# A change to a kernel

A Trainium2 kernel in raw Bass. Each change is traced through the code before it is run; then its result is given, and at the end why.

## The inputs

From the reference program:

~~~python
D_MODEL = 1024
BATCH = 1
SEQ = 512
DEPTH = 1
CTX_LEN = 256
GRID_W = 64
N_MIXERS = 2
EPS = 1e-6
N_MOD = 6
HG_EXPAND = 128
HG_HEADS = D_MODEL // HG_EXPAND
HG_DV = D_MODEL // HG_HEADS
HG_CHUNK = 64
N_HG_PROJ = 5
POOL_WINDOWS = (2, 4, 8, 16)
POOL_GROUPS = len(POOL_WINDOWS)
POOL_GDIM = D_MODEL // POOL_GROUPS
N_EXPERTS = 16
N_EXPERT_GROUPS = 4
EXPERTS_PER_GROUP = N_EXPERTS // N_EXPERT_GROUPS
TOP_K = 2
D_EXPERT = 256
DEPTH_2 = 2
CHUNK = 64
N_CONV_LAYERS = (DEPTH_2 + 1) // 2
N_GDN_LAYERS = DEPTH_2 // 2
CONV_WIDTH = 3
GDN_HEADS = 8
GDN_HEAD_DIM = D_MODEL // GDN_HEADS
GDN_QK_DIM = GDN_HEADS * GDN_HEAD_DIM
GDN_V_DIM = GDN_HEADS * GDN_HEAD_DIM
GDN_CONV_WIDTH = 4
GDN_IN_DIM = 2 * GDN_QK_DIM + 2 * GDN_V_DIM + 2 * GDN_HEADS
N_GROUPS = 8
EXPERTS_PER_GROUP_2 = 8
N_EXPERTS_2 = N_GROUPS * EXPERTS_PER_GROUP_2
D_EXPERT_2 = D_MODEL // 4
D_SHARED = D_MODEL // 2
MOE_BLOCK = 128
NORM_EPS = 1e-6
_drawn_inputs = setup_inputs
def setup_inputs(seed=0):
    out = dict(first_inputs(seed))
    for name, value in second_inputs(seed + 1).items():
        if name != "x":
            out[name + "_2"] = value
    return out
def setup_inputs(seed=0):
    import zlib
    import numpy as np
    out = dict(_drawn_inputs(seed))
    spreads = {}
    factors = {'ctx': 27.267,
     'c_ctx': 6.793,
     'hg_lb_bwd': 2.975,
     'gdn_norm_w_2': 14.11,
     'moe_group_b_2': 5.052,
     'moe_expert_b_2': 5.57,
     'hg_lb_fwd': 4.157}
    for name, (base, spread) in spreads.items():
        noise = np.random.default_rng([zlib.crc32(name.encode()), seed]).standard_normal(out[name].shape)
        drawn = base * np.exp(spread * noise) if base else spread * noise
        out[name] = __import__('jax').numpy.asarray(drawn.astype(out[name].dtype))
    for name, factor in factors.items():
        out[name] = (out[name] * factor).astype(out[name].dtype)
    return out
~~~

## The kernel

This version passes the check below. Parts that the changes do not touch are left out, as marked.

~~~python
F = 1024
NTOK = 512
NCTX = 256
EPS = 1e-6
class Dry:
    def __getattr__(self, name):
        return lambda *a, **k: self
    def __enter__(self):
        return self
    def __exit__(self, *a):
        return False
    def __gt__(self, other):
        return self
class Line:
    def __init__(self, name, sem, marks):
        self.name, self.sem, self.marks = name, sem, marks
    def begin(self, e):
        self.e, self.n, self.passed = e, 0, {}
    def mark(self, *label):
        self.n += 1
        if label:
            self.marks[label] = (self.sem, self.n)
        return self.sem, 1
    def here(self):
        return (self.sem, self.n)
    def end(self, name):
        self.marks["end", name, self.name] = self.here()
    def wait_ge(self, *marks):
        for m in marks:
            if m is not None and m[1] > self.passed.get(m[0], 0):
                self.e.wait_ge(m[0], m[1])
                self.passed[m[0]] = m[1]
    def skip(self, before):
        if before:
            self.e.wait_ge(self.sem, before)
        if self.n > before:
            self.e.sem_inc(self.sem, self.n - before)
class Arrive:
    def __init__(self, sem, marks):
        self.sem, self.marks, self.n = sem, marks, 0
    def next(self, *label):
        self.n += 1
        if label:
            self.marks[label] = (self.sem, 16 * self.n)
        return self.sem, 16
    def skip(self, e, before):
        if before:
            e.wait_ge(self.sem, 16 * before)
        if self.n > before:
            e.sem_inc(self.sem, 16 * (self.n - before))
class Turn:
    def __init__(self, which, held):
        self.which, self.held, self.n = list(which), held, 0
    def take(self, done):
        i = self.which[self.n % len(self.which)]
        self.n += 1
        before, self.held[i] = self.held.get(i), done
        return i, before
def program(nc, I, out):
# ... lines 60 to 73 left out
    def sem(name):
        return ctx.enter_context(nc.semaphore(name))
    RINGN = 8
    second = {}
    AR0 = RINGN * 2048
    for at_, n in ((2048, 2 * 2048), (6 * 2048 + 1024, 1024), (AR0 + 30976, 1024), (2 * 2048, 2 * 2048), (4 * 2048, 4 * 2048), (AR0 + 23040, 2048), (AR0 + 29184, 512), *((AR0 + o, 4096) for o in (6144, 8192, 12288, 16384, 18432, 20480, 27136)),
                   *((AR0 + o, 6144) for o in (0, 17408, 23552))):
# ... lines 81 to 83 left out
    ring = sb("ring", [128, RINGN * 2048])
# ... lines 85 to 120 left out
    marks, bank_of, slot_of, pair_of = {}, {}, {}, {}
    state = {}
    P, V, A, G = (Line(n, sem(n + "_done"), marks) for n in ("pe", "ve", "ac", "gp"))
    S = Line("sp", None, marks)
    d_ring = [sem(f"d_ring{i}") for i in range(8)]
    d_more = [sem(f"d_more{i}") for i in range(9)]
    names_of_loads = ("xc", "xl", "stage", "rows", "z0", "z1", "zq", "x", "wba", "x2", "router0", "router1", "router2",
# ... lines 128 to 133 stand in the diff
        if m is None and not state["dry"]:
            raise KeyError(label)
        return m
    def fresh(dry):
        state.clear()
        state["dry"] = dry
# ... lines 140 to 145 stand in the diff
        return state["d"][name]
    def banks(*which):
        return Turn(which, state["banks"])
    def slots(*which):
        return Turn(which, state["slots"])
    def meet(line, name):
        line.wait_ge(*(at("end", name, o) for o in ("pe", "ve", "ac", "gp") if o != line.name), line.here())
    def bank(*label):
        return PS[:, bank_of.get(label, 0), :]
    def take(turn, *label, done=None):
        bank_of[label], before = turn.take(done or ("ev", *label))
# ... lines 157 to 160 left out
        return P.e.matmul(o, l, r, start=st, stop=sp)
# ... lines 162 to 165 left out
    def tr(o, i):
        return P.e.transpose(o, i, ident[:, :])
    def act(o, i, f, *label, **kw):
        A.wait_ge(A.here())
        A.e.activation(o, i, f, **kw).then_inc(*A.mark(*label))
    def tables():
        A.e.preload_act_table_set("natural_log_exp_and_others")
    def tt(o, a, b, op, *label):
        V.wait_ge(V.here())
        V.e.tensor_tensor(o, a, b, op).then_inc(*V.mark(*label))
    def ts(o, a, s1, s2, op0, op1, *label):
        V.wait_ge(V.here())
# ... lines 178 to 181 left out
    def stt(o, a, s, b, op0, op1, *label):
        V.wait_ge(V.here())
        V.e.scalar_tensor_tensor(o, a, s, b, op0, op1).then_inc(*V.mark(*label))
    def red(o, a, op, *label):
        V.wait_ge(V.here())
        V.e.tensor_reduce(o, a, AX, op).then_inc(*V.mark(*label))
    def cp(o, a, *label):
        V.wait_ge(V.here())
        V.e.tensor_copy(o, a).then_inc(*V.mark(*label))
    def recip(o, a, *label):
        V.wait_ge(V.here())
        V.e.reciprocal(o, a).then_inc(*V.mark(*label))
    def gtt(o, a, b, op, *label):
        G.wait_ge(G.here())
        G.e.tensor_tensor(o, a, b, op).then_inc(*G.mark(*label))
    def gcp(o, a, *label):
        G.wait_ge(G.here())
        G.e.tensor_copy(o, a).then_inc(*G.mark(*label))
    def fill(o, v, *label):
        G.wait_ge(G.here())
        G.e.memset(o, v).then_inc(*G.mark(*label))
    def sel(o, i, pattern, base, cm, *label, op=ALU.is_ge, fillv=0.0):
        G.wait_ge(G.here())
        G.e.affine_select(out=o, in_=i, pattern=pattern, compare_op=op, fill=fillv,
                          base=base, channel_multiplier=cm).then_inc(*G.mark(*label))
    EXTRA = {8: 14336, 9: 4096, 10: 6144, 11: 29768, 12: 23040, 13: 27136, 14: 25088, 15: 14336, 16: 15360}
    def unit(*label, k=8, n=2048):
# ... lines 209 to 219 stand in the diff
        load(turn, src, 8, ("lo", *label), *label)
    def pair(*label):
        i = pair_of.get(label, 0)
        return [second[4 * 2048][:, (2 * i + j) * 2048:(2 * i + j + 1) * 2048].rearrange("p (k n) -> p k n", k=8) for j in range(2)]
    def high(done, *label):
        pair_of[label], before = state["pairs"]["turn"].take(done)
        A.wait_ge(at("ld", *label), at(*before) if before else None)
        act(pair(*label)[0], unit(*label), ACT.Copy, "hi", *label)
    def low(*label):
        hi, lo = pair(*label)
        V.wait_ge(at("ld", *label), at("hi", *label))
# ... lines 231 to 252 left out
    for name, src in (("gnorm", I["hg_gnorm"][0]), ("rb", I["router_b"]),
                      ("gb0", I["moe_group_b_2"][0]), ("eb0", I["moe_expert_b_2"][0]),
                      ("gb1", I["moe_group_b_2"][1]), ("eb1", I["moe_expert_b_2"][1]),
                      ("alog", I["gdn_a_log_2"][0]), ("dt", I["gdn_dt_bias_2"][0])):
# ... lines 257 to 270 left out
    xn_d = nc.dram_tensor("xn_d", (NTOK, F), f32, kind="Internal").ap()
# ... lines 272 to 280 left out
    def consts_gp():
# ... lines 282 to 305 left out
        G.wait_ge(G.here())
        G.e.iota(ioti, pattern=[[1, 128]], base=0, channel_multiplier=0).then_inc(*G.mark())
        gcp(iota[:, :], ioti)
        G.wait_ge(G.here())
        G.e.iota(ioti[:, 0:4], pattern=[[128, 4]], base=1, channel_multiplier=1).then_inc(*G.mark())
        gcp(tok1[:, :], ioti[:, 0:4])
        G.wait_ge(G.here())
        G.e.tensor_scalar(tile128[:, :], tok1[:, :], tok1[:, 0:1], None, ALU.subtract).then_inc(*G.mark())
        G.wait_ge(G.here())
        G.e.tensor_scalar(thr[:, 0:16], iota[:, 1:17], 32.0, None, ALU.mult).then_inc(*G.mark())
        G.wait_ge(G.here())
        G.e.tensor_scalar(thr[:, 16:24], iota[:, 1:9], 128.0, None, ALU.mult).then_inc(*G.mark("consts"))
    MODS = [(I["w_mod"][0], 0, 2, colA[:, BM:BM + 48], m1)]
# ... lines 319 to 322 left out
    def mod_pe(n):
        which = MODS[n // 24][1]
        w, g, r = unit("mod", n, k=2), n // 4, n % 4
        b = PS[:, 3, 0:256]
        P.wait_ge(at("ld", "mod", n), at("crep"), at("ev", "mod", g - 1) if r == 0 and g else None)
# ... lines 328 to 342 left out
    def mod_ve(g):
        _, _, nv, bias, dest = MODS[g // 6]
# ... lines 345 to 351 left out
    def first_sp():
        S.e.dma_start(xc, I["ctx"][0].rearrange("(t p) d -> p t d", p=128)).then_inc(*D("xc").next("ld", "xc"))
        S.e.dma_start(xl, I["x"][0].rearrange("(t p) d -> p t d", p=128)).then_inc(*D("xl").next("ld", "xl"))
        S.wait_ge(at("stage0"))
        for j, r, src in STAGED:
            S.e.dma_start(stage[r:r + src.shape[0], j, :], src).then_inc(*D("stage").next("ld", "stage"))
        turn = slots(*range(8))
        for n in range(8):
            mod_sp(n, turn)
        for o, src in ROWS:
            S.e.dma_start(o, src.partition_broadcast(128)).then_inc(*D("rows").next("ld", "rows"))
    def first_pe():
        turn = state["all"] = banks(0, 1, 2, 4, 5, 6, 7)
        b = take(turn, "cols")
        P.wait_ge(at("ident"), at("ld", "stage"))
# ... lines 367 to 382 left out
    def first_ve():
        V.e.memset(stage, 0.0).then_inc(*V.mark("stage0"))
        for o in crep:
            V.wait_ge(V.here())
# ... lines 387 to 402 left out
    def first_ac():
# ... lines 404 to 407 left out
        A.wait_ge(at("ld", "xc"), at("ld", "xl"), at("eps"))
# ... lines 409 to 426 left out
        turn = slots(0, 1)
        turn.n = 1
# ... lines 429 to 436 left out
        turn = state["all"]
# ... lines 438 to 451 left out
    def value_ve():
# ... lines 453 to 462 left out
        V.wait_ge(at("ld", "rows"))
# ... lines 464 to 501 left out
    def value_gp():
# ... lines 503 to 506 left out
        for ne, c_, p in ((16, 128, 128),):
            o = y_ds[ne][ne * c_:, :]
            G.e.dma_start(o.rearrange("(t p) d -> p t d", p=p), bc(zrow[0:p].unsqueeze(1), o.shape[0] // p, F)).then_inc(*D("zero").next("zero"))
# ... lines 510 to 535 left out
    def half_sp(key, h, done):
        c0 = {"q": 0, 0: 2 * F, 1: 3 * F}[key] + 128 * h
        S.wait_ge(at(*done))
        S.e.dma_start(hraw[key], w_in[:, c0:c0 + 128].rearrange("(k p) n -> p k n", p=128)).then_inc(*D(f"z{key}" if key != "q" else "zq").next("ld", "h", key, h))
# ... lines 540 to 549 left out
        turn = slots(0, 4)
# ... lines 551 to 588 left out
    def scores_pe(it):
        d, i_ = it % 2, it % 2
        turn = state["body"]
        ba, bb = take(turn, "kda", it), take(turn, "kdb", it)
# ... lines 593 to 631 left out
        for _ in proj_pe(0):
# ... lines 633 to 635 left out
        for _ in proj_pe(1):
# ... lines 637 to 661 left out
    def split_ac(key, it, slot):
        h = it // 2
        label = ("hq", h) if key == "q" else ("h", it)
# ... lines 665 to 668 left out
        A.wait_ge(at("ld", "h", key, h), at("ps", "z", it - 1) if key != "q" and it else None)
# ... lines 670 to 732 left out
        for _ in elem_ac(0):
# ... lines 734 to 759 left out
    def split_ve(key, it, slot):
        h = it // 2
        label = ("hq", h) if key == "q" else ("h", it)
        V.wait_ge(at("ld", "h", key, h), at("hi", *label))
# ... lines 764 to 769 left out
    def elem_ve(it):
# ... lines 771 to 784 left out
        V.wait_ge(V.here())
# ... lines 786 to 812 left out
    def scores_ve(it):
        d = it % 2
        V.wait_ge(at("ps", "sc", it), V.here())
# ... lines 816 to 821 left out
        before = None
# ... lines 823 to 848 left out
        for _ in elem_ve(0):
# ... lines 850 to 875 left out
    def elem_gp(it):
        G.wait_ge(at("y", it), at("ev", "zl", it), G.here())
# ... lines 878 to 902 left out
    def transposed2_ac(dst, name, ab_=None, full=None):
        for k in range(9):
# ... lines 905 to 907 left out
            if k:
                j = k - 1
                A.wait_ge(at("ps", name, j), at("ev", name, j) if full is not None else None)
# ... lines 911 to 963 left out
    def gate_sp():
        turn = slots(0, 1)
# ... lines 966 to 968 left out
        S.wait_ge(at("ps", "g", 3, 1))
        S.e.dma_start(x, I["x"][0].rearrange("(t p) d -> p t d", p=128)).then_inc(*D("x").next("ld", "x"))
        turn = slots(2, 3, 0)
# ... lines 972 to 983 left out
        turn = state["all"]
# ... lines 985 to 1001 left out
    def gate_ve():
# ... lines 1003 to 1025 left out
        V.wait_ge(at("ld", "x"), at("ev", "g1row", 1))
# ... lines 1027 to 1061 left out
    def gate_gp():
# ... lines 1063 to 1065 left out
        G.wait_ge(G.here())
        for i, a in enumerate((ABS1[:, 32:48], abn[0][1], abn[1][1])):
            G.e.dma_start(ab_d[i].rearrange("s (k p) -> p s k", p=128), a.rearrange("p (s k) -> p s k", k=8),
                          allow_slow_non_contiguous=True).then_inc(*D("ab_d").next("ab_d"))
        G.wait_ge(at("ab_d"))
        for i, a in enumerate(abm):
            G.e.dma_start(a.rearrange("p (s k) -> p s k", k=8), ab_d[i].rearrange("s (p k) -> p s k", p=128),
                          allow_slow_non_contiguous=True).then_inc(*D("abp").next("ld", "abp"))
    XN, H2T = view(4096, 4, F), view(8192, 8, 512)
    RT0 = 12288
    XG = [view(16384 + 1024 * i, F) for i in range(3)]
# ... lines 1077 to 1089 left out
        act(DIAG, src, ACT.Square, accum_out=rs[:, c:c + 1])
# ... lines 1091 to 1180 left out
            h2T_ac(m, t)
    class Moe:
        def __init__(self, i, before, NE, ab_, weights, shared, gate_col, router):
            self.i, self.before, self.NE, self.ab, self.weights, self.shared = i, before, NE, ab_, weights, shared
            self.gate_col, self.router = gate_col, router
            self.G_, self.C, self.NTH, self.NOV = (1, 128, 3, 7) if i == 0 else (4, 32, 15, 32)
            self.W = self.C
# ... lines 1188 to 1193 stand in the diff
            self.place = RT0
            self.wr = wrt[:, 0:8 * self.NR].rearrange("p (k n) -> p k n", n=self.NR)
            self.hs2 = [slice(self.W * h, self.W * h + self.W) for h in range(self.G_)]
            tmp, NB, NOV = self.tmp, self.NB, self.NOV
            self.R = self.G_ * self.C
            ng, eg = (4, 4) if i == 0 else (8, 8)
            self.eg = eg
# ... lines 1201 to 1203 left out
            self.es, self.o1, self.c1 = (tmp(4, eg) for _ in range(3))
# ... lines 1205 to 1231 left out
    MO = [Moe(0, "h", 16, abm[0], (I["moe_w_gate"][0], I["moe_w_up"][0], I["moe_w_down"][0]), None, m1[:, 40:48, 0], [I["router_w"]])]
    for i in range(2):
        MO.append(Moe(i + 1, "cg"[i], 64, abm[i + 1], (I["moe_w_gate_2"][i], I["moe_w_up_2"][i], I["moe_w_down_2"][i]),
                      (I["shared_w_gate_2"][i], I["shared_w_up_2"][i], I["shared_w_down_2"][i]), gts[i][1],
                      [I["moe_group_w_2"][i], I["moe_expert_w_2"][i], I["shared_gate_w_2"][i]]))
    def maybe(line, cond, body, *arrivals):
        n0, passed, a0 = line.n, dict(line.passed), [a.n for a in arrivals]
        with line.e.If(cond):
            body()
        with line.e.Else():
            line.skip(n0)
# ... lines 1243 to 1248 stand in the diff
    def overflow(m, line, count, body, *arrivals):
        def rest(j):
            body(m.NS + j)
            if j + 1 < m.NV:
                maybe(line, count > m.G_ * (j + 1), lambda: rest(j + 1), *arrivals)
        j0 = m.NP - m.NS
        maybe(line, count > m.G_ * j0, lambda: rest(j0), *arrivals)
    def router_sp(m):
        if m.i:
            S.wait_ge(at("ps", "L", m.i - 1))
        c = 0
        for src in m.router:
            n = src.shape[1]
            S.e.dma_start(m.wr[:, :, c:c + n], src.rearrange("(p k) n -> p k n", p=128), allow_slow_non_contiguous=True).then_inc(*D(f"router{m.i}").next("router", m.i))
            c += n
    def moe_load(m, turn, n, ws, hs_=None):
        if n >= m.NS:
            extra_load(m, turn, n, ws)
            return
        for w in ws:
            for h in hs_ or range(m.G_):
                load(turn, m.weights[w][m.G_ * n + h].rearrange("(p k) n -> p k n", p=128), (8, 8, 2)[w], done_with(m, n, w), "m", m.i, n, w, h)
    def extra_load(m, turn, n, ws):
        S.wait_ge(at("ei", m.i))
        for w in ws:
            src = None
            if not state["dry"]:
                e = S.e.value_load(m.eii[0:1, n - m.NS:n - m.NS + 1], min_val=0, max_val=m.NE - 1)
                src = m.weights[w][bass.ds(e, 1)].rearrange("a (p k) n -> p (a k) n", p=128)
# ... lines 1278 to 1285 stand in the diff
                wt, k = m.weights[w], (8, 8, 2)[w]
                def fetch():
                    src = None
# ... lines 1289 to 1299 stand in the diff
    def piece_sp(m, q):
        p, w, h = q // 4, q // 2 % 2, q % 2
        src = m.shared[w][:, 256 * p:256 * p + 256].rearrange("(p h k) n -> p h k n", h=2, k=4)[:, h]
        load(slots(15 + h), src, 4, ("ps", "sh", m.i, p, w, h), "sh", m.i, p, w, h, n=1024)
    def shared_down_sp(m, j):
        load(slots((11, 8)[j]), m.shared[2][256 * j:256 * j + 256, :].rearrange("(k p) n -> p k n", p=128), 2, ("ps", "sd", m.i, 3, 1), "sd", m.i, j)
    def expert_sp(m, turn, n, w, h):
        load(turn, m.weights[w][m.G_ * n + h].rearrange("(p k) n -> p k n", p=128), 8, done_with(m, n, w), "m", m.i, n, w, h)
    def begin_sp(m, turn):
        free = ("ps", "cv", 11, 1) if m.i == 1 else ("ps", "rc", 7, 1)
        state["slots"].update({12: free, 13: free, 14: ("sq2", m.before, 3), 15: m.after, 16: m.after, 9: None, 10: None})
# ... lines 1311 to 1318 left out
        S.wait_ge(at("xn_d", m.i), at("ps", "h2T", m.i, 3, 1))
# ... lines 1320 to 1326 left out
    def moe_sp(m, turn):
        if m.shared:
            begin_sp(m, turn)
        else:
            moe_load(m, turn, 0, (0, 1))
            moe_load(m, turn, 1, (0, 1))
        for n in range(m.NP):
            if m.shared and 2 <= n <= 5:
                piece_sp(m, n + 2)
            if m.shared and n in (6, 8):
                if n == 6:
                    state["slots"][11] = ("tokf2", m.i)
# ... lines 1339 to 1355 stand in the diff
        turn = state["units"]
# ... lines 1357 to 1363 stand in the diff
        b2 = take(turn, "gu", m.i, n, 0), take(turn, "gu", m.i, n, 1)
        P.wait_ge(at("ev", "ta", m.i, n), at("ev", "tb", m.i, n))
        for w, b in enumerate(b2):
            P.wait_ge(*(at("ld", "m", m.i, n, w, h) for h in range(m.G_)))
            us = [unit("m", m.i, n, w, h) for h in range(m.G_)]
            for k in range(8):
                for h in range(m.G_):
                    i = mm(b[m.hs2[h], 0:256], XGT[n % 2][:, k, m.C * h:m.C * h + m.W], us[h][:, k, :], k == 0, k == 7)
            i.then_inc(*P.mark("ps", "gu", m.i, n, w))
            if between and w == 0:
                next(between, None)
    def hidden_pe(m, n):
        b = take(state["units"], "hid", m.i, n)
        P.wait_ge(at("ev", "gu", m.i, n, 1))
        for f in range(2):
            i = tr(b[:, f * 128:(f + 1) * 128], AA[n % 2][:, f * 128:(f + 1) * 128])
        i.then_inc(*P.mark("ps", "hid", m.i, n))
    def down_pe(m, n):
        turn = state["units"]
        b2 = take(turn, "down", m.i, n, 0), take(turn, "down", m.i, n, 1)
        P.wait_ge(at("ev", "hid", m.i, n), *(at("ld", "m", m.i, n, 2, h) for h in range(m.G_)))
        us = [unit("m", m.i, n, 2, h, k=2) for h in range(m.G_)]
        for f, b in enumerate(b2):
            for k in range(2):
                for h in range(m.G_):
                    i = mm(b[m.hs2[h], :], AT[n % 2][:, k, m.hs2[h]], us[h][:, k, f * 512:(f + 1) * 512], k == 0, k == 1)
        i.then_inc(*P.mark("ps", "down", m.i, n))
    def combine_pe(m, n):
        P.wait_ge(at("W", m.i, n), at("ev", "down", m.i, n, 1))
        for t in range(4):
            for f in range(2):
                b = take(state["units"], "cm", m.i, n, t, f)
                for j in range(2):
                    i = mm(b, WT[:, 128 * t:128 * t + 128], YP[j][:, 512 * f:512 * f + 512], j == 0, j == 1)
                i.then_inc(*P.mark("ps", "cm", m.i, n, t, f))
    def shared_pe(m):
        turn = state["side"]
        for p in range(2):
            for w in range(2):
                b2 = [take(turn, "sh", m.i, p, w, f) for f in range(2)]
                for h in range(2):
                    u = unit("sh", m.i, p, w, h, k=4, n=1024)
                    P.wait_ge(at("ld", "sh", m.i, p, w, h))
# ... lines 1407 to 1413 left out
        for t in range(4):
            for n in range(2):
                b = take(turn, "sd", m.i, t, n)
                P.wait_ge(at("ld", "sd", m.i, 0), at("ld", "sd", m.i, 1), at("ev", "sh", m.i, 1, 1, 1))
# ... lines 1418 to 1422 left out
    def prep_pe(m):
        b = take(state["all"], "crow", m.i)
        P.wait_ge(at("bb", m.i), at("router", m.i))
# ... lines 1426 to 1428 left out
    def prep_ve(m, step):
        if step == 0:
            V.wait_ge(at("ld", "abp"))
# ... lines 1432 to 1458 left out
    def tokens_pe(m, name, n0, n1):
        b = take(state["units"], name, m.i, done=({"tok": "idx", "tok2": "idx2"}[name] if m.i == 0 else {"tok": "tokf", "tok2": "tokf2"}[name], m.i))
        o = b[0:m.R, 0:n1 - n0]
        op3, _, obp, obt = one_hots(m, n1 - n0)
# ... lines 1463 to 1474 left out
    def moe_pe(m):
# ... lines 1476 to 1486 left out
        logits_pe(m, 3).then_inc(*P.mark("ps", "L", m.i))
        more = shared_pe(m) if m.shared else iter(())
        next(more, None)
        positions_pe(m)
        next(more, None)
        tokens_pe(m, "tok", 0, m.NS)
# ... lines 1493 to 1498 stand in the diff
            for _ in range(side_steps(n) - early):
# ... lines 1500 to 1515 stand in the diff
                    shares_pe(m, "share2", m.NV)
            if n == m.row_at:
# ... lines 1518 to 1549 stand in the diff
            for f in range(2):
                V.wait_ge(at("ps", "down", m.i, n), at("hi", "y", m.i, n, f))
                stt(YP[1][:, 512 * f:512 * f + 512], bank("down", m.i, n, f), m.ws[:, n:n + 1], YP[0][:, 512 * f:512 * f + 512].bitcast(f32),
                    ALU.mult, ALU.subtract, "ev", "down", m.i, n, f)
            return
# ... lines 1555 to 1561 stand in the diff
            for f in range(2):
                o, b = XN[:, t, 512 * f:512 * f + 512], bank("cm", m.i, n, t, f)
                V.wait_ge(at("ps", "cm", m.i, n, t, f))
                if n:
                    tt(o, b, o, ALU.add, "ev", "cm", m.i, n, t, f)
                else:
                    cp(o, b, "ev", "cm", m.i, n, t, f)
# ... lines 1569 to 1584 left out
        for _ in range(n):
# ... lines 1586 to 1600 left out
    def unit_of(m):
# ... lines 1602 to 1606 left out
        V.wait_ge(V.here())
        V.e.tensor_single_scalar(hi, hi, m.G_ - 1, ALU.bitwise_and).then_inc(*V.mark())
# ... lines 1609 to 1612 left out
    def unit_hots(m, n0, n1, *label):
        n = n1 - n0
        _, oba, obp, obt = one_hots(m, n)
# ... lines 1616 to 1643 left out
    def route_ve(m):
# ... lines 1645 to 1666 left out
        V.wait_ge(V.here())
# ... lines 1668 to 1686 left out
        V.wait_ge(V.here())
# ... lines 1688 to 1693 left out
    def gates_of_ve(m, step):
        if m.i == 0:
            if step == 1:
                cand = RTX[:, 1024:1024 + 128].rearrange("p (t n e) -> p t n e", n=2, e=16)
                V.wait_ge(V.here())
# ... lines 1699 to 1717 left out
    def more_places_ve(m, step):
        NE, NTH, NOV = m.NE, m.NTH, m.NOV
        if step == 0:
# ... lines 1721 to 1726 left out
            V.wait_ge(V.here())
# ... lines 1728 to 1732 left out
        elif step == 1:
            pp, ee, oo, bb, ff = m.pp, m.ee, m.oo, m.bb, m.ff
# ... lines 1735 to 1766 left out
    def moe_ve(m):
# ... lines 1768 to 1770 left out
        more = shared_ve(m) if m.shared else iter(())
        turn_ve(m, 0)
        gates_of_ve(m, 1)
        if m.shared:
            shares_ve(m, "share", m.NS)
            columns_ve(m, 0, m.NS)
# ... lines 1777 to 1818 stand in the diff
            V.wait_ge(at("a0", t))
            V.wait_ge(at("comb", m.i, 2 * t + 1))
            stt(XN[:, t, :], m.ybuf[2 * t + 1], m.w12[:, t, 1:2], XN[:, t, :], ALU.mult, ALU.add, "mix", m.i, t)
            tt(XN[:, t, :], XN[:, t, :], GROW, ALU.mult)
            tt(x[:, t, :], x[:, t, :], XN[:, t, :], ALU.add, "mix", m.i, t)
        def final(t):
            V.wait_ge(at("sq", "m0", t))
            stt(x[:, t, :], x[:, t, :], rs[:, t:t + 1], FROW, ALU.mult, ALU.mult, "x", "m0", t)
        V.wait_ge(at("ev", ("row", m.i), 1), at("ev", "frow", 1) if m.i == 0 else None)
        def after(t):
            post_ve(f"m{m.i}", t)
            if m.i == 1 and t == 3:
                norm_x_ve("m1", 1)
        tiles_ve(mix, final if m.i == 0 else after)
        if m.i == 1:
# ... lines 1834 to 1849 stand in the diff
        act(YB[n % 2][:, 512:1024], bank("down", m.i, n, 1), ACT.Copy, "ev", "down", m.i, n, 1)
        A.wait_ge(at("ev", "down", m.i, n, 0), A.here())
        A.e.dma_start(m.y_d[128 * n:128 * n + 128, :], YB[n % 2]).then_inc(*D(f"y{n % 2}").next("y", m.i, n))
    def shared_ac(m):
        for p in range(2):
            for j in range(8):
                if j == 3:
                    for f in range(2):
                        A.wait_ge(at("ps", "sh", m.i, p, 0, 1), at("ps", "gu", m.i, 0, 0))
                        act(SHA[:, 2 * p + f, :], bank("sh", m.i, p, 0, f), ACT.Silu, "ev", "sh", m.i, p, 0, f)
                yield
    def h2T_ac(m, t):
        A.wait_ge(at("xn", m.before, t))
        A.e.dma_start(xn_d[128 * t:128 * t + 128, :], XN[:, t, :]).then_inc(*D(f"xn_d{m.i}").next("xn_d", m.i))
        A.wait_ge(at("ps", "h2T", m.i, t, 1))
        act(H2T[:, 4:8, t * 128:(t + 1) * 128], bank("h2T", m.i, t, 1).rearrange("p (k s) -> p k s", s=128), ACT.Copy, "ev", "h2T", m.i, t, 1)
    def moe_ac(m):
        A.wait_ge(at("ld", "abp"))
# ... lines 1868 to 1870 left out
        else:
            A.wait_ge(at("ps", "L", m.i))
            for k in range(8):
                act(H2T[:, k, :], H2T[:, k, :], ACT.Identity, "h2", m.i, k, scale=m.ab[:, k:k + 1], bias=m.ab[:, 8 + k:9 + k])
            A.wait_ge(at("v2", m.i))
            act(m.gl, m.gl, ACT.Exp)
            act(m.sgate, m.sgate, ACT.Exp, scale=-1.0)
# ... lines 1878 to 1909 stand in the diff
            for t in range(4):
# ... lines 1911 to 1927 stand in the diff
        G.wait_ge(at(*m.after))
        fill(m.M[:, 4:5], 0.0, "mz", m.i)
# ... lines 1930 to 1943 stand in the diff
        G.wait_ge(at("yi", m.i), at("y", m.i, m.NB - 2), at("y", m.i, m.NB - 1))
        for i in range(8):
            G.e.indirect_dma_start(
                out=m.ybuf[i], out_offset=None, in_=m.y_d, in_offset=bass.IndirectOffsetOnAxis(ap=m.yi[:, i // 2, i % 2:i % 2 + 1], axis=0),
                bounds_check=m.NY - 1, oob_is_err=False).then_inc(*state["comb"][i].next("comb", m.i, i))
    wc = I["conv_in_w_2"][0]
# ... lines 1950 to 1965 left out
        turn = slots(0, 1, 2, 3)
# ... lines 1967 to 1972 left out
        turn = state["all"]
# ... lines 1974 to 2022 left out
    def conv_ac():
        A.wait_ge(at("ps", "down", 0, MO[0].NB - 1))
# ... lines 2025 to 2072 left out
    baT, ba = tl(128), tl(4, 16)
# ... lines 2074 to 2097 left out
    def gates_first_pe():
        turn = state["all"]
# ... lines 2100 to 2104 left out
        P.wait_ge(at("ld", "wba"), at("wba0"))
# ... lines 2106 to 2109 left out
        i.then_inc(*P.mark("ps", "ba"))
    def gates_pe():
        turn = state["all"]
        yield
        b = take(turn, "bat")
        P.wait_ge(at("ev", "ba"))
        tr(b[:, 0:128], baT).then_inc(*P.mark("ps", "bat"))
        yield
        yield
        prep_pe(MO[2])
        b = take(turn, "gc")
        P.wait_ge(at("gg"))
        for x_, (m, src) in enumerate(((mf, gg), (b64, gg), (ident, beta))):
            o = b[:, 32 * x_:32 * x_ + 32].rearrange("p (t c i) -> p t c i", c=2, i=4)
            for c in range(2):
                for g, hv in enumerate(HV):
                    i = mm(o[hv, :, c, :], m[:, 64 * c:64 * c + 64], src[:, :, 4 * g:4 * g + 4], True, True)
# ... lines 2127 to 2133 stand in the diff
        transposed2_ve(hG, "hG", abn[1][0], hGf)
    def gates_ve():
        V.wait_ge(at("ps", "ba"))
        cp(baT, bank("ba")[:, 0:128], "ev", "ba")
        yield
        V.wait_ge(at("ps", "bat"))
        cp(ba, bank("bat")[:, 0:128].rearrange("p (t n) -> p t n", n=32)[:, :, 0:16], "ev", "bat")
        tt(gg, ba[:, :, 8:16], bc(ROWV["dt"].unsqueeze(1), 4, 8), ALU.add, "gg0")
# ... lines 2142 to 2164 left out
    def gates_first_ac():
        A.wait_ge(at("x", "m1", 3))
        A.e.dma_start(x_d.rearrange("(t p) d -> p t d", p=128), x).then_inc(*D("x_d").next("x_d"))
# ... lines 2168 to 2190 left out
        for _ in range(12):
# ... lines 2192 to 2194 left out
        for _ in range(8):
            next(N, None)
            next(U)
        for _ in N:
# ... lines 2199 to 2208 left out
        for _ in U:
            pass
    def heads_sp():
        for j, (s, h) in enumerate(GW):
            S.wait_ge(at("lo", "gw", j - 2) if j > 1 else at(*state["slots"][0]))
            c0 = F * s + 128 * h
            S.e.dma_start(graw[j % 2], wi[:, c0:c0 + 128].rearrange("(k p) n -> p k n", p=128)).then_inc(*D(f"z{j % 2}").next("ld", "gw", j))
# ... lines 2216 to 2259 left out
        turn, T = state["sol"], Ts[i % 2]
        bk2, bq = take(turn, "kk", i), take(turn, "qk", i)
        P.wait_ge(*(at("made", m, i) for m in range(4)))
        for b, s, label in ((bk2, 1, "kk"), (bq, 0, "qk")):
# ... lines 2264 to 2328 left out
    def low_unit(j):
        hi, lo = gparts[j % 2]
        V.wait_ge(at("ld", "gw", j), at("hi", "gw", j))
# ... lines 2332 to 2420 left out
    def high_unit(j):
        A.wait_ge(at("ld", "gw", j), at("ps", "pre", j - 2) if j > 1 else at(*state["before gdn"][j]))
# ... lines 2423 to 2565 left out
        turn = state["all"] = banks(4, 5, 6, 7, 0, 1, 2, 3)
# ... lines 2567 to 2598 left out
    def chunks_ve():
# ... lines 2600 to 2635 left out
        V.wait_ge(at("ld", "x2"))
# ... lines 2637 to 2671 left out
    def gdn_sp():
        S.e.dma_start(WBA[:, :, 0:16], wi[:, 4096:4112].rearrange("(k p) n -> p k n", p=128), allow_slow_non_contiguous=True).then_inc(*D("wba").next("ld", "wba"))
# ... lines 2674 to 2678 left out
        S.wait_ge(*(at("end", "heads", o) for o in ("pe", "ve", "ac", "gp")))
        state["slots"][3] = None
        turn = slots(3, 0)
        for u in range(1, 4):
            load2(turn, cols_of(w_out, 256 * u), "go", u)
        S.wait_ge(at("lo", "oT2", 1, 3))
        S.e.dma_start(x, x_d.rearrange("(t p) d -> p t d", p=128)).then_inc(*D("x2").next("ld", "x2"))
# ... lines 2686 to 2725 left out
    def scalar(e):
# ... lines 2727 to 2738 left out
        e.wait_ge(d_sem["out"], 16 * D("out").n)
# ... lines 2740 to 2783 left out
~~~

## The check

Each version is built for the chip and then run in the instruction-level simulator with its race detector on. The run must end, and the outputs must be finite and agree with the reference within bounds. A version can fail by a data race, a semaphore race, a deadlock, NaN or inf, wrong values, a read of memory that it has not written, or a refusal by the build. The simulator fills memory that was never written with NaN and refuses most reads of bytes that still belong to an earlier tile.

## Change 1, to the kernel above

~~~diff
--- before.py
+++ after.py
@@ -128,6 +128,7 @@
                       "xn_d0", "xn_d1", "xn_d2", "y0", "y1", "xg0", "xg1", "xg2", "x_d", "out", "zero", "ab_d", "abp")
     d_sem = {n: sem("d_" + n) for n in names_of_loads}
     d_comb = [sem(f"d_comb{i}") for i in range(8)]
+    d_more_w = [[sem(f"d_more_w{j}_{i}") for i in range(8)] for j in range(2)]
     d_over = [[sem(f"d_over{j}_{i}") for i in range(n)] for j, n in enumerate((7, 8, 8))]
     def at(*label):
         m = marks.get(label)
@@ -140,6 +141,7 @@
         state["slots"], state["banks"], state["pairs"] = {}, {}, {}
         state["ring"] = {i: Arrive(s, marks) for i, s in enumerate(d_ring + d_more)}
         state["d"] = {n: Arrive(s, marks) for n, s in d_sem.items()}
+        state["further"] = [{i: Arrive(s, marks) for i, s in enumerate(row)} for row in d_more_w]
         state["comb"] = [Arrive(s, marks) for s in d_comb]
         state["over"] = [[Arrive(s, marks) for s in row] for row in d_over]
     def D(name):
@@ -209,11 +211,11 @@
         s = slot_of.get(label, 0)
         a = ring[:, s * 2048:s * 2048 + n] if s < RINGN else view(EXTRA[s], n)
         return a.rearrange("p (k n) -> p k n", k=k)
-    def load(turn, src, k, done, *label, n=2048):
+    def load(turn, src, k, done, *label, n=2048, arrive=None):
         slot_of[label], before = turn.take(done)
         if before:
             S.wait_ge(at(*before))
-        S.e.dma_start(unit(*label, k=k, n=n), src).then_inc(*state["ring"][slot_of[label]].next("ld", *label))
+        S.e.dma_start(unit(*label, k=k, n=n), src).then_inc(*(arrive or state["ring"])[slot_of[label]].next("ld", *label))
     def cols_of(w, c0):
         return w[:, c0:c0 + 256].rearrange("(k p) n -> p k n", p=128)
     def load2(turn, src, *label):
@@ -1188,6 +1190,8 @@
             self.NS, self.NV = NE // self.G_, self.NOV // self.G_
             self.NB = self.NS + self.NV
             self.NP = self.NS + (0 if i else 2)
+            self.K = 9 if i else None
+            self.order = [*range(10), *range(self.NS, self.NB), *range(10, self.NS)] if i else [*range(self.NB)]
             self.y_d, self.NY = y_ds.get(NE), (NE + self.NOV) * self.C
             self.th = thr[:, 16:16 + self.NTH] if self.G_ == 1 else thr[:, 0:self.NTH]
             self.NR = 16 if i == 0 else 73
@@ -1243,6 +1247,9 @@
             for a, b in zip(arrivals, a0):
                 a.skip(line.e, b)
         line.passed = passed
+    def ago(m, n, d):
+        at_ = m.order.index(n)
+        return m.order[at_ - d] if at_ >= d else None
     def count_of(m, line):
         line.wait_ge(at("ei", m.i))
         return line.e.value_load(m.nvi[0:1, 0:1], min_val=0, max_val=m.NOV)
@@ -1278,8 +1285,8 @@
             load(turn, src, (8, 8, 2)[w], done_with(m, n, w), "m", m.i, n, w, 0)
     def done_with(m, n, w):
         return ("ps", "down", m.i, n) if w == 2 else ("ps", "gu", m.i, n, w)
-    def moe_load_more(m, turn, n, count):
-        ring_ = [state["ring"][i] for i in range(8)]
+    def moe_load_more(m, turn, n, count, arrive=None):
+        arrivals = [(arrive or state["ring"])[i] for i in range(8)]
         for w in range(3):
             for h in range(m.G_):
                 j = m.G_ * (n - m.NS) + h
@@ -1289,11 +1296,42 @@
                     if not state["dry"]:
                         e = S.e.value_load(m.eii[0:1, j:j + 1], min_val=0, max_val=m.NE - 1)
                         src = wt[bass.ds(e, 1)].rearrange("a (p k) n -> p (a k) n", p=128)
-                    load(turn, src, k, done_with(m, n, w), "m", m.i, n, w, h)
+                    load(turn, src, k, done_with(m, n, w), "m", m.i, n, w, h, arrive=arrive)
                 if h:
-                    maybe(S, count > j, fetch, *ring_)
+                    maybe(S, count > j, fetch, *arrivals)
                 else:
                     fetch()
+    def further_sp(m, turn, count):
+        first = turn.n % 8
+        more = Turn([turn.which[(first + i) % 8] for i in range(8)], turn.held)
+        def go_on(j):
+            arrived, held, n, passed = {i: a.n for i, a in state["ring"].items()}, dict(turn.held), turn.n, dict(S.passed)
+            moe_load(m, turn, m.K + 1, (0, 1))
+            after = {i: a.n for i, a in state["ring"].items()}, dict(turn.held), turn.n
+            set_back(arrived, held, n)
+            S.passed = passed
+            return after
+        def set_back(arrived, held, n):
+            for i, a in state["ring"].items():
+                a.n = arrived[i]
+            turn.held.clear()
+            turn.held.update(held)
+            turn.n = n
+        def rest(j):
+            if j == m.NV:
+                return go_on(j)
+            passed, held = dict(S.passed), dict(turn.held)
+            with S.e.If(count > m.G_ * j):
+                moe_load_more(m, more, m.NS + j, count, state["further"][m.i - 1])
+                after = rest(j + 1)
+            turn.held.clear()
+            turn.held.update(held)
+            S.passed = dict(passed)
+            with S.e.Else():
+                after = go_on(j)
+            S.passed = passed
+            return after
+        set_back(*rest(0))
     SIDE = (1, 2, 1, 2, 2, 1, 2, 1, 0, 2, 2, 2, 2)
     def side_steps(n):
         return SIDE[n] if n < len(SIDE) else 0
@@ -1339,17 +1377,21 @@
                 else:
                     state["slots"][8] = ("ps", "sh", m.i, 1, 1, 1)
                 shared_down_sp(m, n // 8)
-            if n:
+            if n and n - 1 != m.K:
                 moe_load(m, turn, n - 1, (2,))
-            if 0 < n < m.NP - 1:
+            if n == m.K:
+                moe_load(m, turn, n, (2,))
+                further_sp(m, turn, count_of(m, S))
+            elif 0 < n < m.NP - 1:
                 moe_load(m, turn, n + 1, (0, 1))
             if n == 4 and m.i < 2:
                 router_sp(MO[m.i + 1])
-        count = count_of(m, S)
         moe_load(m, turn, m.NP - 1, (2,))
-        overflow(m, S, count, lambda n: moe_load_more(m, turn, n, count), *(state["ring"][i] for i in range(8)))
+        if m.K is None:
+            count = count_of(m, S)
+            overflow(m, S, count, lambda n: moe_load_more(m, turn, n, count), *(state["ring"][i] for i in range(8)))
         if m.shared:
-            S.wait_ge(at("ps", "cm", m.i, m.NB - 1, 3, 1))
+            S.wait_ge(at("ps", "cm", m.i, m.NS - 1, 3, 1))
         else:
             S.wait_ge(at("comb", m.i, 7))
     def turn_pe(m, n):
@@ -1357,7 +1399,7 @@
         ba, bb = take(turn, "ta", m.i, n), take(turn, "tb", m.i, n)
         P.wait_ge(at("xg", m.i, n))
         for k in range(8):
-            i = tr((ba, bb)[k // 4][:, (k % 4) * 128:(k % 4) * 128 + 128], XG[n % 3][:, k * 128:(k + 1) * 128])
+            i = tr((ba, bb)[k // 4][:, (k % 4) * 128:(k % 4) * 128 + 128], XG[xg_of(m, n)][:, k * 128:(k + 1) * 128])
         i.then_inc(*P.mark("ps", "turn", m.i, n))
     def gate_up_pe(m, n, between=None):
         turn = state["units"]
@@ -1493,6 +1535,15 @@
         for _ in range(2):
             next(more, None)
         turn_pe(m, 0)
+        def one(n):
+            turn_pe(m, n)
+            gate_up_pe(m, n)
+            last(n)
+        def last(n):
+            hidden_pe(m, n)
+            down_pe(m, n)
+            if m.shared:
+                combine_pe(m, n)
         for n in range(m.NP):
             early = int(n > 0 and side_steps(n) > 0)
             gate_up_pe(m, n, more if early else None)
@@ -1500,16 +1551,22 @@
                 next(more, None)
             if m.shared and n == 0:
                 shares_pe(m, "share", m.NS)
-            if n:
+            open_ = n and n - 1 != m.K
+            if open_:
                 hidden_pe(m, n - 1)
             if m.shared is None and n + 1 < m.NP:
                 turn_pe(m, n + 1)
-            if n:
+            if open_:
                 down_pe(m, n - 1)
-            if m.shared and n + 1 < m.NP:
+            if m.shared and n + 1 < m.NP and n != m.K:
                 turn_pe(m, n + 1)
-            if m.shared and n:
+            if m.shared and open_:
                 combine_pe(m, n - 1)
+            if n == m.K:
+                count = count_of(m, P)
+                last(n)
+                overflow(m, P, count, one)
+                turn_pe(m, n + 1)
             if n == 1:
                 tokens_pe(m, "tok2", m.NS, m.NB)
                 if m.shared:
@@ -1518,32 +1575,23 @@
                 row_pe(DIAG, ("row", m.i), state["side"])
             if n == 6 and m.i == 0:
                 row_pe(DIAG, "frow", state["side"])
+        if m.K is not None:
+            last(m.NP - 1)
+            return
         count = count_of(m, P)
-        hidden_pe(m, m.NP - 1)
-        for _ in more:
-            pass
-        down_pe(m, m.NP - 1)
-        if m.shared:
-            combine_pe(m, m.NP - 1)
-        def one(n):
-            turn_pe(m, n)
-            gate_up_pe(m, n)
-            hidden_pe(m, n)
-            down_pe(m, n)
-            if m.shared:
-                combine_pe(m, n)
+        last(m.NP - 1)
         overflow(m, P, count, one)
     def turn_ve(m, n):
         i, b = n % 2, bank("ta", m.i, n)
-        V.wait_ge(at("ps", "turn", m.i, n), at("ps", "gu", m.i, n - 2, 1) if n > 1 else None)
+        V.wait_ge(at("ps", "turn", m.i, n), at("ps", "gu", m.i, ago(m, n, 2), 1) if n > 1 else None)
         for k in range(4):
             ts(XGT[i][:, k, :], b[:, k * 128:(k + 1) * 128], m.ab[:, k:k + 1], m.ab[:, 8 + k:9 + k], ALU.mult, ALU.add, "ev", "ta", m.i, n)
     def gate_up_ve(m, n):
-        V.wait_ge(at("ps", "gu", m.i, n, 1), at("ev", "gu", m.i, n, 0), at("ps", "hid", m.i, n - 2) if n > 1 else None)
+        V.wait_ge(at("ps", "gu", m.i, n, 1), at("ev", "gu", m.i, n, 0), at("ps", "hid", m.i, ago(m, n, 2)) if n > 1 else None)
         tt(AA[n % 2].rearrange("s (k p) -> s k p", k=2), SG[n % 2].rearrange("s (p k) -> s k p", k=2),
            bank("gu", m.i, n, 1)[:, 0:256].rearrange("s (p k) -> s k p", k=2), ALU.mult, "ev", "gu", m.i, n, 1)
     def hidden_ve(m, n):
-        V.wait_ge(at("ps", "hid", m.i, n), at("ps", "down", m.i, n - 2) if n > 1 else None)
+        V.wait_ge(at("ps", "hid", m.i, n), at("ps", "down", m.i, ago(m, n, 2)) if n > 1 else None)
         cp(AT[n % 2], bank("hid", m.i, n)[:, 0:256].rearrange("p (f s) -> p f s", s=128), "ev", "hid", m.i, n)
     def down_ve(m, n):
         if m.shared:
@@ -1555,7 +1603,7 @@
         V.wait_ge(at("ps", "down", m.i, n), at("y", m.i, n - 2) if n > 1 else None)
         cp(YB[n % 2][:, 0:512], bank("down", m.i, n, 0), "ev", "down", m.i, n, 0)
     def where_ve(m, n):
-        V.wait_ge(at("ps", "cm", m.i, n - 1, 3, 1) if n else None)
+        V.wait_ge(at("ps", "cm", m.i, ago(m, n, 1), 3, 1) if n else None)
         tt(WT.rearrange("p (t s) -> p t s", s=128), bc(iota[:, :].unsqueeze(1), 4, 128), bc(m.tokf[:, n, :].unsqueeze(2), 4, 128), ALU.is_equal, "W", m.i, n)
     def combine_ve(m, n):
         for t in range(4):
@@ -1777,42 +1825,48 @@
             where_ve(m, 0)
             for _ in range(4):
                 next(more)
+        def one(n):
+            if m.shared:
+                where_ve(m, n)
+            turn_ve(m, n)
+            gate_up_ve(m, n)
+            last(n)
+        def last(n):
+            hidden_ve(m, n)
+            down_ve(m, n)
+            if m.shared:
+                combine_ve(m, n)
         for n in range(m.NP):
             gate_up_ve(m, n)
             for _ in range(side_steps(n)):
                 next(more, None)
             if m.shared and n == 0:
                 share_ve(m, "share", 0, m.NS)
-            if n:
+            open_ = n and n - 1 != m.K
+            if open_:
                 hidden_ve(m, n - 1)
             if m.shared is None and n + 1 < m.NP:
                 turn_ve(m, n + 1)
-            if n:
+            if open_:
                 down_ve(m, n - 1)
-            if m.shared and n + 1 < m.NP:
+            if m.shared and n + 1 < m.NP and n != m.K:
                 turn_ve(m, n + 1)
-            if m.shared and n:
+            if m.shared and open_:
                 combine_ve(m, n - 1)
                 where_ve(m, n)
+            if n == m.K:
+                count = count_of(m, V)
+                last(n)
+                overflow(m, V, count, one)
+                turn_ve(m, n + 1)
+                where_ve(m, n + 1)
             if n < 2:
                 more_places_ve(m, n + 1)
-        count = count_of(m, V)
-        hidden_ve(m, m.NP - 1)
-        for _ in more:
-            pass
-        down_ve(m, m.NP - 1)
-        if m.shared:
-            combine_ve(m, m.NP - 1)
-        def one(n):
-            if m.shared:
-                where_ve(m, n)
-            turn_ve(m, n)
-            gate_up_ve(m, n)
-            hidden_ve(m, n)
-            down_ve(m, n)
-            if m.shared:
-                combine_ve(m, n)
-        overflow(m, V, count, one)
+        if m.K is None:
+            count = count_of(m, V)
+        last(m.NP - 1)
+        if m.K is None:
+            overflow(m, V, count, one)
         def mix(t):
             if m.shared:
                 return
@@ -1834,16 +1888,16 @@
             norm_x_ve("m1", 3)
     def turn_ac(m, n):
         i, b = n % 2, bank("tb", m.i, n)
-        A.wait_ge(at("ps", "turn", m.i, n), at("ps", "gu", m.i, n - 2, 1) if n > 1 else None)
+        A.wait_ge(at("ps", "turn", m.i, n), at("ps", "gu", m.i, ago(m, n, 2), 1) if n > 1 else None)
         for k in range(4, 8):
             act(XGT[i][:, k, :], b[:, (k - 4) * 128:(k - 3) * 128], ACT.Identity, "ev", "tb", m.i, n, scale=m.ab[:, k:k + 1], bias=m.ab[:, 8 + k:9 + k])
     def gate_up_ac(m, n):
-        A.wait_ge(at("ps", "gu", m.i, n, 0), at("ev", "gu", m.i, n - 2, 1) if n > 1 else None)
+        A.wait_ge(at("ps", "gu", m.i, n, 0), at("ev", "gu", m.i, ago(m, n, 2), 1) if n > 1 else None)
         act(SG[n % 2], bank("gu", m.i, n, 0)[:, 0:256], ACT.Silu, "ev", "gu", m.i, n, 0)
     def down_ac(m, n):
         if m.shared:
             for f in range(2):
-                A.wait_ge(at("ps", "down", m.i, n), at("ps", "cm", m.i, n - 1, 3, 1) if n else at("ev", "share", m.i), at("ev", "share2", m.i) if n >= m.NS else None)
+                A.wait_ge(at("ps", "down", m.i, n), at("ps", "cm", m.i, ago(m, n, 1), 3, 1) if n else at("ev", "share", m.i), at("ev", "share2", m.i) if n >= m.NS else None)
                 act(YP[0][:, 512 * f:512 * f + 512], bank("down", m.i, n, f), ACT.Copy, "hi", "y", m.i, n, f, scale=m.ws[:, n:n + 1])
             return
         A.wait_ge(at("ps", "down", m.i, n), at("y", m.i, n - 2) if n > 1 else None)
@@ -1878,32 +1932,38 @@
             act(m.v12[:, :, 1], m.v12[:, :, 1], ACT.Exp, "v2e", m.i)
         more = shared_ac(m) if m.shared else iter(())
         turn_ac(m, 0)
+        def one(n):
+            turn_ac(m, n)
+            gate_up_ac(m, n)
+            if m.K is None:
+                tables()
+            down_ac(m, n)
         for n in range(m.NP):
             gate_up_ac(m, n)
             for _ in range(4 * (n == 0) + side_steps(n)):
                 next(more, None)
             if n == m.NP - 1:
-                for _ in more:
-                    pass
                 tables()
             if m.shared is None and n + 1 < m.NP:
                 turn_ac(m, n + 1)
-            if n:
+            if n and n - 1 != m.K:
                 down_ac(m, n - 1)
-            if m.shared and n + 1 < m.NP:
+            if m.shared and n + 1 < m.NP and n != m.K:
+                turn_ac(m, n + 1)
+            if n == m.K:
+                count = count_of(m, A)
+                down_ac(m, n)
+                overflow(m, A, count, one)
                 turn_ac(m, n + 1)
             if n == m.row_at:
                 row_ac(GROW, ("row", m.i))
             if n == 6 and m.i == 0:
                 row_ac(FROW, "frow")
-        count = count_of(m, A)
+        if m.K is None:
+            count = count_of(m, A)
         down_ac(m, m.NP - 1)
-        def one(n):
-            turn_ac(m, n)
-            gate_up_ac(m, n)
-            tables()
-            down_ac(m, n)
-        overflow(m, A, count, one, D("y0"), D("y1"))
+        if m.K is None:
+            overflow(m, A, count, one, D("y0"), D("y1"))
         name = f"m{m.i}"
         if m.i == 0:
             A.wait_ge(at("w12", m.i))
@@ -1911,17 +1971,25 @@
                 A.wait_ge(at("comb", m.i, 2 * t))
                 act(XN[:, t, :], m.ybuf[2 * t], ACT.Copy, "a0", t, scale=m.w12[:, t, 0:1])
         def first(t):
-            A.wait_ge(at("ev", "cm", m.i, m.NB - 1, t, 1) if m.shared else at("mix", m.i, t))
+            A.wait_ge(at("ev", "cm", m.i, m.NS - 1, t, 1) if m.shared else at("mix", m.i, t))
             square(x[:, t, :] if m.i == 0 else XN[:, t, :], t, "sq", name, t)
         def stored(t):
             A.wait_ge(at("x", name, t))
             A.e.dma_start(out[0, t * 128:(t + 1) * 128, :], x[:, t, :]).then_inc(*D("out").next("out"))
         tiles_ac(name if m.i < 2 else None, first, (lambda t: again_ac(name, t)) if m.i < 2 else stored)
+    def xg_of(m, n):
+        return n % 3 if m.K is None or n < m.NS else (m.K + 2 + (n - m.NS) % 2) % 3
+    def xg_before(m, n):
+        if m.K is None:
+            return n - 3 if n > 2 else None
+        mine = [u for u in m.order if xg_of(m, u) == xg_of(m, n)]
+        i = mine.index(n)
+        return mine[i - 1] if i else None
     def gather_gp(m, n):
         d = D(f"xg{n % 3}") if n < m.NP else state["over"][m.i][n - m.NS]
-        G.wait_ge(at("idx" if n < m.NS else "idx2", m.i), at("xn_d", m.i), at("zx", m.i), at("ps", "turn", m.i, n - 3) if n > 2 else None)
+        G.wait_ge(at("idx" if n < m.NS else "idx2", m.i), at("xn_d", m.i), at("zx", m.i), at("ps", "turn", m.i, xg_before(m, n)) if xg_before(m, n) is not None else None)
         G.e.indirect_dma_start(
-            out=XG[n % 3][0:m.G_ * m.C], out_offset=None, in_=xn_d,
+            out=XG[xg_of(m, n)][0:m.G_ * m.C], out_offset=None, in_=xn_d,
             in_offset=bass.IndirectOffsetOnAxis(ap=m.idx[0:m.G_ * m.C, n:n + 1], axis=0),
             bounds_check=NTOK - 1, oob_is_err=False).then_inc(*d.next("xg", m.i, n))
     def moe_gp(m):
@@ -1930,14 +1998,17 @@
         for o in XG:
             fill(o, 0.0, "zx", m.i)
         for n in range(m.NP):
+            if m.K is not None and n == m.K + 2:
+                overflow(m, G, count_of(m, G), lambda u: gather_gp(m, u))
             gather_gp(m, n)
             if n == (5 if m.shared else 3):
                 G.wait_ge(at("sq2", m.before, 3), at("ps", "gu", m.i, 1, 1) if m.shared else None)
                 row_gp(m.gate_col, DIAG, ("row", m.i))
             if n == 6 and m.i == 0:
                 row_gp(colD[:, 64:72], DIAG, "frow", at("ps", ("row", m.i), 1))
-        count = count_of(m, G)
-        overflow(m, G, count, lambda n: gather_gp(m, n))
+        if m.K is None:
+            count = count_of(m, G)
+            overflow(m, G, count, lambda n: gather_gp(m, n))
         if m.shared:
             fill(RTY[:, 0:1], 0.0, "passed", m.i)
             return
@@ -2127,7 +2198,7 @@
         i.then_inc(*P.mark("ps", "gc"))
         yield
     def gates_first_ve():
-        V.wait_ge(at("ps", "cm", 1, MO[1].NB - 1, 3, 1), at("passed", 1), V.here())
+        V.wait_ge(at("ps", "cm", 1, MO[1].NS - 1, 3, 1), at("passed", 1), V.here())
         V.e.memset(WBA[:, :, 16:32], 0.0).then_inc(*V.mark("wba0"))
         V.end("gdn")
         meet(V, "gdn")
~~~

### Trace

1. Hunks, in order.
   - 16 new semaphores `d_more_w` (2 rows of 8); `state["further"]` holds an `Arrive` for each.
   - `load` gains `arrive`.
   - `Moe` gains `K` (9 for i=1,2) and `order`; new `ago`.
   - `moe_load_more` gains `arrive`; new `further_sp`.
   - `moe_sp` loads unit 9's w2 early, then the overflow, then unit 10; its end wait names unit NS-1.
   - `turn_pe` reads `XG[xg_of]`.
   - `moe_pe`, `moe_ve`, `moe_ac` run the overflow after unit 9 and drop the drain of `more`.
   - V and A waits use `ago`.
   - `first` and `gates_first_ve` wait on NS-1.
   - `gather_gp` and `moe_gp` gather the overflow before unit 11, with new buffer choices.

2. Constants for i=1: G_=4, NS=16, NOV=32, NV=8, NB=24, NP=16. `order` is 0..9, 16..23, 10..15. Parity runs 9 odd, 16 even, ..., 23 odd, 10 even, so the n%2 buffers (XGT, SG, AA, AT) still alternate. `ago(10,2)`=22, `ago(16,2)`=8, `ago(17,2)`=9, `ago(11,2)`=23: each is the previous user of the same buffer. For i=0 `order` is plain and `ago` gives n-2.

3. Is a mark of unit 22 reached when the overflow is skipped? `maybe` calls `line.skip(n0)`, which waits for the line's own count and adds the missing marks. PE's skip follows unit 9's last `cm` mark, so a `gu`, `hid`, `down` or `cm` mark of units 22 or 23 implies units 8 and 9 finished. V's skip follows `combine_ve(9)`. Each skip waits only on its own line, so none blocks another.

4. PSUM banks: unit 10's `take` may find a skipped overflow label held by V, while the bank's true last user was an earlier unit. Can PE overwrite it early? PE's `gate_up_pe(9)` waited on `ev tb 9`. `hidden_pe(9)` waited on `ev gu 9 1`, which waited on A's `ev gu 9 0`. `combine_pe(9)` waited on `ev down 9 1`, after A's `hi y`. The `cm` banks are cleared by V before its skip. Every true user is covered.

5. Engine order around n=9.
   - PE: gu9, hid8, down8, cm8, last(9), overflow, turn10.
   - V: gu9, hid8, down8, cm8, `where_ve(9)`, last(9), overflow, turn10, `where_ve(10)`.
   - A: gu9, down8, down9, overflow, turn10.
   - At n=10 `open_` is false on PE and V, so unit 9 is not repeated, and W10 is made once. PE then does turn11; at n=11 gu11, hid10, down10, turn12, cm10. V and A match.

6. SP and ring slots, in groups of four: 7w2, 9w0, 9w1, 8w2, 9w2. 8w2 waits on gu9 w0 and 9w2 on gu9 w1; PE issues both before down8. Without overflow 10w0 waits on down8 and 10w1 on down9. With one overflow unit, u.w0 waits on down8, u.w1 on down9, u.w2 on gu(u) w0; then 10w0 waits on down(u) and 10w1 on gu(u) w1. All precede `turn_pe(10)`. Next, 11w0 and 11w1 wait on gu10, and at n=11 10w2 waits on gu11 w0, issued before down10. No cycle forms.

7. Semaphore counts over different branches: `go_on` is emitted in nine places. Each time ring counts, `held`, `turn.n` and `S.passed` are put back, so unit 10 gets the same slots, the same ring semaphores and values on every path. `more` is a separate `Turn`, so the overflow does not move `turn.n`. Unit 10's eight loads replace all eight held entries, so what is carried out of the outermost Else is valid for every path. `held` is cleared and updated in place and stays `state["slots"]`.

8. Could overflow DMAs and ring DMAs share a count? Overflow loads use `state["further"][m.i - 1]`, one row per shared MoE, starting at zero. PE waits on them only inside its own matching If. A skipped fetch for h>0 is made up by `maybe` through the same `arrivals`, which waits for earlier arrivals first. A skipped slot keeps an older weight that PE had already waited for, so it is written and finite. Row keys 0..7 suffice if the turn has eight slots; its creation is left out, while the earlier code skipped exactly `range(8)`.

9. Gathers: order 0..10, 16..23, 11..15. `xg_of`: 8→2, 9→0, 10→1, 16→2, 17→0, ..., 22→2, 23→0, 11→2, 12→0, 13→1. `xg_before`: 16→8, 17→9, 18→16, 11→22, 12→23, 10→7, 13→10. Unit 10 sits in buffer 1, which no overflow uses. Gather 10 is issued before the overflow, so `turn_pe(10)` does not wait on a later gather. The semaphore xg2 is used by 8 then 11: PE waited on 8 before turn 8, and gather 11 waits on PE's turn 22 mark. Overflow gathers keep their own `d_over` semaphores.

10. The removed drains `for _ in more`: SIDE sums to 20. PE has four steps beforehand, V four, A four at n=0: 24. `shared_ac` prints 16 yields. The visible structure, eight sd pieces after them, gives 24; the cumulative count reaches 16 at n=7, and n=9..12 carry eight. The yields of the PE and V generators are partly left out; nothing printed leaves work behind.

11. Data needed earlier: `ei`, `tokf2`, `idx2` and `share2` come from second-set routing started at n=1 (`tokens_pe(... "tok2")`, `shares_pe(... "share2")`, `more_places_ve` for n<2). The waits `at("ei")`, `at("ev","share2")` and `idx2` remain, and no producer is placed after n=9 in the printed loops. V reaches them in program order before its overflow.

12. Activation tables: `tables()` stays out of the early overflow for i>0, and runs at n=15 after the last Silu; for i=0 `one` still calls it. Ending waits: unit 15 is now last, and S, A's `first` and `gates_first_ve` name NS-1. Left-out lines that might name NB-1 cannot be judged. Semaphores: 26 load names, 8+9 ring, 8, 23, 4 and 16 new stay below the 256 on the core, of which some are reserved. Value loads on SP are as many as before.

13. Weighing: no fault is met. The riskiest new access is unit 10's weights loaded into slots that overflow units may have held; it closes on `S.wait_ge(at(*before))` with `held` kept per branch, and on `set_back`. The forecast is a pass, with residual doubt over left-out users of the end mark and the generator tails.

Verdict before the run: it passes the check (chance of passing: 82 in 100).

### Result

The version passed the check. It also gave the right result on a Trainium2 chip.

## Why change 1 passed

A near version deadlocked:

~~~text
DeadlockException: Deadlock detected!
simulate(): machine quiescent with 5 timeline(s) still parked — deadlock:
  Core 0: SP waits for an instruction of its own.
  The program has branches, so an instruction said to be still to come may never run.
  Core 0: SP is stuck at I-3799 (EventSemaphore, just after kernel.py:218): d_more_w0 (Sem155) is 16 and must be >= 208. SP I-3954 (DMACopy, kernel.py:218) would add 16, but comes 62 instructions after this wait, on the same engine; 10 more instructions would add to it.
[cut]
~~~

From that version to this one (the hunks that bear on the fault; 2 others are left out):

~~~diff
--- before.py
+++ after.py
@@ -129,5 +129,5 @@
     d_sem = {n: sem("d_" + n) for n in names_of_loads}
     d_comb = [sem(f"d_comb{i}") for i in range(8)]
-    d_more_w = [sem(f"d_more_w{i}") for i in range(8)]
+    d_more_w = [[sem(f"d_more_w{j}_{i}") for i in range(8)] for j in range(2)]
     d_over = [[sem(f"d_over{j}_{i}") for i in range(n)] for j, n in enumerate((7, 8, 8))]
     def at(*label):
@@ -142,5 +142,5 @@
         state["ring"] = {i: Arrive(s, marks) for i, s in enumerate(d_ring + d_more)}
         state["d"] = {n: Arrive(s, marks) for n, s in d_sem.items()}
-        state["further"] = {i: Arrive(s, marks) for i, s in enumerate(d_more_w)}
+        state["further"] = [{i: Arrive(s, marks) for i, s in enumerate(row)} for row in d_more_w]
         state["comb"] = [Arrive(s, marks) for s in d_comb]
         state["over"] = [[Arrive(s, marks) for s in row] for row in d_over]
@@ -1323,5 +1323,5 @@
             passed, held = dict(S.passed), dict(turn.held)
             with S.e.If(count > m.G_ * j):
-                moe_load_more(m, more, m.NS + j, count, "further")
+                moe_load_more(m, more, m.NS + j, count, state["further"][m.i - 1])
                 after = rest(j + 1)
             turn.held.clear()
~~~

The place that could most easily have broken is the arrival count of the overflow loads. In `further_sp` the `with S.e.Else():` branch only calls `go_on(j)`. Unlike `maybe`, it never calls `a.skip` for the overflow semaphores. While the program is written, each `Arrive` therefore counts all overflow loads, but at run time a semaphore counts only those taken.

Per shared MoE that is 8 units of 3 × 4 loads, 96 over eight slots: 12 per semaphore, or 192. The near version had one set for both MoEs, so MoE 2 began its count at 12. Its first load on slot 0 made it 13, and the `skip` for an unfetched `h` then waited for 16 × 13 = 208. The message gives that number, `d_more_w0 (Sem155) is 16 and must be >= 208`. The 16 is MoE 2's own first load, so MoE 1 likely took no overflow. The message does not name the wait; `maybe`'s `skip` is the likely one.

`state["further"][m.i - 1]` gives each MoE its own row from zero. Inside one MoE the written count is exact: reaching unit j means the earlier units ran, `maybe` makes up unfetched loads, and nothing waits on the row after its If. This rule comes from the code.

The ring counts hold on every path through `set_back`, because `go_on` issues the same eight loads of unit 10.

The trace in hindsight. The forecast was right. Step 8 decided it: "one row per shared MoE, starting at zero" is the line that separates the passing version from the near one. It did not state why the rows are needed, namely that the Else of `further_sp` makes up nothing, and step 13 ranked unit 10's weight slots as riskier. Recounted: nine `go_on` places, the `ago` values, the `xg_of` and `xg_before` values, a SIDE sum of 20, and 16 reached at n=7. Steps 8, 10, 11 and 12 rest partly on left-out lines: the turn's creation, the generator tails, the producer of `ei`, and other users of the end mark. The pass settles those doubts for the check's input; overflow counts that it did not reach are not run.

To carry over. When a runtime branch issues semaphore increments that its Else does not make up, check that no later code, a second pass of the same routine included, waits on that semaphore with the count carried on from writing the program. A set per pass that starts at zero keeps it exact.
